# A change to a kernel

A Trainium2 kernel in raw Bass. Each change is traced through the code before it is run; then its result is given, and at the end why.

## The inputs

From the reference program:

~~~python
D_MODEL = 1024
BATCH = 1
SEQ = 1024
DEPTH = 2
DEC_BATCH = 8
DEC_SEQ = 4
PAST_LEN = 4096
PAGE_SIZE = 128
N_MIXERS = 2
HEAD_DIM = 64
A_HEADS = 12
A_KV_HEADS = 4
A_GROUP = A_HEADS // A_KV_HEADS
WINDOW = 128
BLOCK = 128
W_BUF = min(WINDOW, PAST_LEN)
B_WIDTH = 768
B_GROUPS = 4
B_GROUP_DIM = B_WIDTH // B_GROUPS
CHUNK = 128
X_HEADS = 4
X_WIDTH = X_HEADS * HEAD_DIM
N_MEM = 256
D_FF = 2816
CONV_W = 3
N_A = (DEPTH + 1) // 2
N_B = DEPTH // 2
A_Q = A_HEADS * HEAD_DIM
A_KV = A_KV_HEADS * HEAD_DIM
A_IN = A_Q + 2 * A_KV + X_WIDTH
A_OUT = A_Q + X_WIDTH
B_IN = 2 * B_WIDTH + X_WIDTH
B_OUT = B_WIDTH + X_WIDTH
EPS = 1e-6
NEG = -1e30
kernel_name = 'swa_sink_gmlp_chunk_memattn_convffn_step'
~~~

The reference program's inputs, by name, type and shape:

~~~text
x_prompt: float32 [1, 1024, 1024]
x_sample: float32 [8, 4, 1024]
cache_win_k: float32 [1, 8, 128, 4, 64]
cache_win_v: float32 [1, 8, 128, 4, 64]
cache_mem_k: float32 [2, 8, 256, 4, 64]
cache_mem_v: float32 [2, 8, 256, 4, 64]
state_conv: float32 [2, 8, 2, 2816]
mem_prompt: float32 [1, 256, 1024]
norm1_g: float32 [2, 1024]
norm2_g: float32 [2, 1024]
mem_norm_g: float32 [2, 1024]
w_in_a: float32 [1, 1024, 1536]
q_norm_a: float32 [1, 64]
k_norm_a: float32 [1, 64]
sinks_a: float32 [1, 12]
w_out_a: float32 [1, 1024, 1024]
w_in_b: float32 [1, 1024, 1792]
v_norm_b: float32 [1, 768]
w_s_b: float32 [1, 4, 128, 128]
b_s_b: float32 [1, 4, 128]
w_out_b: float32 [1, 1024, 1024]
w_mem_kv: float32 [2, 1024, 512]
xq_norm: float32 [2, 64]
xk_norm: float32 [2, 64]
w_ffn_in: float32 [2, 1024, 5632]
conv_w: float32 [2, 3, 2816]
conv_b: float32 [2, 2816]
w_down: float32 [2, 2816, 1024]
~~~

## The kernel

This version passes the check below. Parts that the changes do not touch are left out, as marked.

~~~python
from contextlib import ExitStack
import concourse.bass as bass
from concourse import mybir
F32 = mybir.dt.float32
F32R = mybir.dt.float32r
ACT = mybir.ActivationFunctionType
ALU = mybir.AluOpType
AX = mybir.AxisListType.X
P = 128
D_MODEL = 1024
KD = D_MODEL // P
SEQ = 1024
# ... lines 13 to 15 left out
T = TS + SEQ
# ... lines 17 to 23 left out
D_FF = 2816
NF = D_FF // P
NG = NF // 2
EPS = 1e-6
N_MEMU = 8
IN_A, IN_B, OUT_U = 12, 14, 8
FFN_UNITS = 3 * NF
R_INA = 0
R_OUTA = R_INA + IN_A
R_INB = R_OUTA + OUT_U
R_OUTB = R_INB + IN_B
S_INA = N_MEMU
S_OUTA = S_INA + IN_A
S_FFN = [S_OUTA + OUT_U, 0]
S_INB = S_FFN[0] + FFN_UNITS
S_OUTB = S_INB + IN_B
S_FFN[1] = S_OUTB + OUT_U
N_STREAM = S_FFN[1] + FFN_UNITS
O_OUTA = S_OUTA
O_INB = O_OUTA + OUT_U
# ... lines 44 to 105 left out
HT, HC = T // 2, T // 4
HK = KD // 2
HB = HK * P
NPAIR = 2 * NG
NPROD = 7
GPAIRS = 2
NGRP = (NG - 1) // GPAIRS
# ... lines 113 to 121 left out
SPILL = {"B11": 0, "T4": 1, "B21": 2, "B22": 3, "T1": 4, "T2": 5, "T3": 6}
DBLOCK = ["T2", "B11", "T1", "T3", "B21", "B22", "T4"]
# ... lines 124 to 132 left out
def down_unit(f):
    return 1 + 6 * (f // 2) + (4 if f // 2 < NG - 1 else 3) + f % 2
# ... lines 135 to 143 left out
def hybrid_step(nc, d, o, slopes):
    ctx = ExitStack()
    with ctx:
# ... lines 147 to 178 left out
        conv_c = put("conv_c", [P, 2, NF, 4])
        state_at = cursor[0]
        state_in = put("state_in", [P, NF, 16])
        state_out_at = cursor[0]
        state_out = put("state_out", [P, NF, 18])
# ... lines 184 to 292 left out
        t2_hi = put("t2_hi", [P, HK, HT], F32R)
# ... lines 294 to 300 left out
        t2_lo = put("t2_lo", [P, HK, HT], F32R)
# ... lines 302 to 310 left out
        t2_f = put("t2_f", [P, HK, HT])
# ... lines 312 to 331 left out
        t_buf = put("t_buf", [P, 3, HT])
# ... lines 333 to 356 left out
        rb = put("rb", [P, T])
# ... lines 358 to 371 left out
        proj = sem("chunks_projected")
# ... lines 373 to 423 left out
        silued, c_scaled = sem("silu_done"), sem("silu_scaled")
        st_copied = sem("conv_state_copied")
        halves_scaled, operand_sum = sem("second_halves_scaled"), sem("operand_sums")
        operand_cut, operand_low = sem("operand_high"), sem("operand_low")
        ffn_landed = [sem(f"ffn_raw_landed{s}") for s in range(3)]
        w_summed, w_cut, w_ready = sem("weight_sums"), sem("weight_block_high"), sem("weight_block_low")
        prod = sem("products_done")
        p1_copied, taken = sem("first_product_copied"), sem("pair_parts_taken")
        a_normed, up_scaled, g_summed = sem("conv_input_normed"), sem("up_multiplied"), sem("g_sums")
        spilled = sem("g_spilled")
        g_landed = [sem(f"g_landed{k}") for k in range(NPROD)]
        g_cut, g_ready = sem("g_high"), sem("g_low")
        added, p1_added = sem("down_parts_added"), sem("first_products_added")
        std_done, std_added = sem("last_down_projected"), sem("last_down_added")
        spill = nc.dram_tensor("g_spill", [NG - 1, P, NPROD, HT], F32).ap()
        flat_hi = w_hi[:, :, :].rearrange("p s n -> p (s n)")
        flat_lo = w_lo[:, :, :].rearrange("p s n -> p (s n)")
        flat_sum = w_sum[:, :, :].rearrange("p s n -> p (s n)")
        def block_of(flat, j):
            if j < NPROD * NPAIR:
                return flat[:, HB * (j % 4):HB * (j % 4 + 1)]
# ... lines 445 to 451 stand in the diff
                return block_of(flat_sum, j)
            at = DB * ["S1", "S2", "S4", "S3"].index(name)
            flat = sums_odd if (pair - NPAIR) % 2 == 1 or pair == NPAIR else sums_even
            return flat[:, at:at + DB].rearrange("p (m n) -> p m n", m=GPAIRS)
        def freed_by(j):
            b = j - NPROD * NPAIR
            return j - 4 if b < 0 else NPROD * NPAIR - 4 + b // 2 if b < 8 else j - 8
        def done(l, j):
            return FFN_PROD * l + j + 1
        def raw_unit(v):
            return (raw[:, 0], raw[:, 1], raw2[:, :])[v % 3]
        def raw_turn(l, v):
            in_two = [u for u in range(2 * NPAIR, 2 * NPAIR + DPAIRS) if u % 3 == v % 3]
            return 16 * ((F_UNITS * l + v) // 3 + 1 + len(in_two) * l + len([u for u in in_two if u <= v]))
        def weight_part(name, v):
            if v < 2 * NPAIR:
                n = v // 2
                a, b = raw_unit(2 * n), raw_unit(2 * n + 1)
# ... lines 470 to 473 left out
        def cut_at(l, name, k):
            at = {"B11": 2 * k, "T1": 2 * k + 1, "T2": 8 + k, "B22": 10, "T3": 11, "B21": 12, "T4": 13}[name]
            return 14 * l + at + 1
        def sum_at(l, name, k):
            at = {"T1": k, "T2": 4 + 3 * k, "T3": 5 + 3 * k if k < 3 else 15, "T4": 6 + 3 * k if k < 3 else 14}[name]
            return 16 * l + at + 1
# ... lines 480 to 495 left out
        def _(sp):
# ... lines 497 to 531 left out
            def load_unit(l, v):
# ... lines 533 to 544 left out
                else:
                    src = d["w"][S_FFN[l] + down_unit(2 * NG - 2 + v - 2 * NPAIR - DPAIRS)]
# ... lines 547 to 553 left out
            def store_g(l, i):
                sp.wait_ge(g_summed, 4 * ((NG - 1) * l + i + 1))
                sp.dma_start(spill[i, :, 0:4, :], c_buf[:, :, :].rearrange("p f (h n) -> p (f h) n", h=2)) \
                    .then_inc(spilled, 16)
                sp.dma_start(spill[i, :, 4:7, :], t_buf[:, :, :]).then_inc(spilled, 16)
# ... lines 559 to 563 left out
            def ffn(l):
# ... lines 565 to 577 left out
                sp.wait_ge(spilled, 32 * ((NG - 1) * l + GPAIRS))
# ... lines 579 to 584 left out
                sp.wait_ge(spilled, 32 * (NG - 1) * (l + 1))
                for g in range(NGRP):
                    for q in range(NOP):
                        if g + 1 < NGRP:
                            if q == 0 and g > 0:
                                sp.wait_ge(prod, done(l, NPROD * (NPAIR + NOP * g) - 1))
                            for k in range(2 * q, min(2 * q + 2, NPROD)):
                                if g == 0 and k == NPROD - 1:
                                    sp.wait_ge(up_scaled, 3 * NG * (l + 1))
# ... lines 594 to 600 left out
            sp.wait_ge(proj, 3 * (R_INA + IN_A))
# ... lines 602 to 623 left out
            sp.wait_ge(proj, 3 * (R_INB + IN_B))
# ... lines 625 to 629 left out
            stream(O_OUTB + 2, O_OUTB + OUT_U, S_OUTB - O_OUTB)
            ffn(1)
        @block.gpsimd
        def _(pool):
            def low(slot, n, hi, lo):
                pool.wait_ge(hi_cut, n + 1)
                pool.tensor_tensor(lo, raw[:, slot], hi.bitcast(F32), ALU.subtract).then_inc(prepped, 1)
# ... lines 637 to 646 left out
            def low_pairs(n0, pairs):
                with pool.Fori(0, pairs) as i:
                    for s in range(2):
                        low_up(2 * i + n0 + s, s, s)
            def low_block(l, j, name, v):
                pool.wait_ge(w_cut, done(l, j))
                whole = sum_of(j, name) if name[0] == "S" else weight_part(name, v)
                pool.tensor_tensor(block_of(flat_lo, j), whole, block_of(flat_hi, j).bitcast(F32), ALU.subtract) \
                    .then_inc(w_ready, 1)
            def slot_free(l, j):
                if j < 4:
                    pool.wait_ge(proj, 3 * ((R_OUTA, R_OUTB)[l] + 7 + j // 2))
                else:
                    pool.wait_ge(prod, done(l, freed_by(j)))
            def sum_block(l, pair, j, name, a, b, op, after=None):
                if pair < NPAIR or pair == NPAIR and name in ("S3", "S4"):
                    slot_free(l, j)
                elif pair == NPAIR:
                    pool.wait_ge(taken, 6 * (NPAIR * (l + 1) - 1))
# ... lines 666 to 672 stand in the diff
            def pair_first(l, n):
                j, v = NPROD * n, 2 * n
                low_block(l, j, "A11", v)
                pool.wait_ge(ffn_landed[(v + 1) % 3], raw_turn(l, v + 1))
                sum_block(l, n, j + 1, "S1", weight_part("A21", v), weight_part("A22", v), ALU.add)
            def pair_middle(l, n):
                j, v = NPROD * n, 2 * n
                sum_block(l, n, j + 2, "S2", weight_part("A11", v), block_of(flat_sum, j + 1), ALU.subtract, after="S1")
                pool.wait_ge(w_summed, sums(l, n, "S2"))
                low_block(l, j + 1, "S1", v)
                sum_block(l, n, j + 3, "S4", weight_part("A12", v), block_of(flat_sum, j + 2), ALU.add)
                pool.wait_ge(w_summed, sums(l, n, "S4"))
                low_block(l, j + 2, "S2", v)
                low_block(l, j + 3, "S4", v)
            def pair_last(l, n):
                j, v = NPROD * n, 2 * n
                sum_block(l, n, j + 4, "S3", weight_part("A21", v), weight_part("A11", v), ALU.subtract)
                low_block(l, j + 4, "S3", v)
                low_block(l, j + 5, "A12", v)
                low_block(l, j + 6, "A22", v)
            def down_weights(l, p):
# ... lines 694 to 698 left out
                sum_block(l, pair, j + DPOS["S2"], "S2", weight_part("A11", v), s1_sum, ALU.subtract, after="S1")
                if p > 0:
                    sum_block(l, pair, j + DPOS["S4"], "S4", weight_part("A12", v), s2_sum, ALU.add, after="S2")
                    sum_block(l, pair, j + DPOS["S3"], "S3", weight_part("A21", v), weight_part("A11", v), ALU.subtract)
# ... lines 703 to 705 left out
                if p == 0:
                    sum_block(l, pair, j + DPOS["S3"], "S3", weight_part("A21", v), weight_part("A11", v), ALU.subtract)
# ... lines 708 to 712 left out
            def low_out_and_add(w, l, o_out):
                for oo in range(KD):
                    if oo + 2 < OUT_U:
# ... lines 716 to 767 left out
            for l in range(2):
                m = mx[l]
                pool.wait_ge(proj, 3 * ((R_INA + IN_A) if l == 0 else (R_INB + IN_B)))
# ... lines 771 to 840 left out
        def _(pe):
# ... lines 842 to 857 left out
            def unit(n, r, slot, w=None, early=None, after=None, cut=None, ws=None, inside=None):
                pe.wait_ge(prepped, n + 1)
                for c in range(NCH):
# ... lines 861 to 863 left out
                    if cut is not None:
                        chunk(slot, slot, c, CUT_ORDER[cut][AHEAD if c == 0 else 0:],
                              lambda k: pe.wait_ge(mx[cut]["o_done"], past(cut, "o_done") + KD * c + CUT_ORDER[cut].index(k) + 1),
                              first=c > 0).then_inc(proj, 1)
                    else:
# ... lines 869 to 873 left out
                        chunk(slot, slot if ws is None else ws, c, range(KD), landed).then_inc(proj, 1)
# ... lines 875 to 923 left out
            def front():
                for q, (u, c) in enumerate(FRONT_X):
# ... lines 926 to 931 left out
                    chunk(u, u, c, range(KD), landed).then_inc(proj, 1)
# ... lines 933 to 1130 left out
            def prompt_attention(l):
# ... lines 1132 to 1154 left out
                def first_outputs():
                    pe.wait_ge(prepped, (O_OUTA, O_OUTB)[l] + 1)
                    pe.wait_ge(m["exped"], 2 * M)
                    pe.wait_ge(freed[0], 3 * ((R_OUTA, R_OUTB)[l] // 2))
# ... lines 1159 to 1274 left out
            def gate_up(l):
                w, r0 = 2 * l + 1, (R_OUTA, R_OUTB)[l]
                operands = [(b11_hi, b11_lo), (t1_hi, t1_lo), (t2_hi, t2_lo), (b22_hi, b22_lo), (t3_hi, t3_lo),
                            (b21_hi, b21_lo), (t4_hi, t4_lo)]
                last_part = [("B11", 3), ("T1", 3), ("T2", 1), ("B22", 0), ("T3", 0), ("B21", 0), ("T4", 0)]
                for n in range(NPAIR):
                    before = 6 * (NPAIR * l + n)
                    for pos in range(NPROD):
                        j = NPROD * n + pos
                        if n == 0:
                            pe.wait_ge(operand_low, cut_at(l, *last_part[pos]))
                            if pos == 0:
                                pe.wait_ge(freed[0], 3 * ((r0 + 6) // 2 + 1))
                            if pos == 1:
                                pe.wait_ge(freed[1], 3 * ((r0 + 7) // 2) + 1)
                            if pos == 2:
                                pe.wait_ge(freed[1], 3 * ((r0 + 7) // 2 + 1))
                        elif pos in (0, 2):
                            pe.wait_ge(taken, before - (1 if pos == 0 else 0))
                        if pos in (3, 4):
                            pe.wait_ge(taken, before + pos - 2)
                        if pos == 5:
                            pe.wait_ge(p1_copied, NPAIR * l + n + 1)
                        if pos == 6:
                            pe.wait_ge(taken, before + 4)
                        pe.wait_ge(w_ready, done(l, j))
                        product(CHAIN[pos], j, operands[pos], range(HK), pos in (0, 1, 2), True)
# ... lines 1302 to 1308 stand in the diff
                ends = 6 * NPAIR * (l + 1)
                for p in range(DPAIRS):
                    g = p // NOP
                    before = NPROD * (DPAIRS * l + p)
                    slots = [down_slot(p), 0, 1, down_slot(p), 0, 1, down_slot(p)]
                    for pos in range(NPROD):
                        j = NPROD * (NPAIR + p) + pos
                        if p % NOP == 0:
                            pe.wait_ge(g_ready, NPROD * (NGRP * l + g) + pos + 1)
                        if pos == 0 and p == 0:
                            pe.wait_ge(silued, NF * (l + 1))
                        if pos == 0 and p == 1:
                            pe.wait_ge(taken, ends)
                        if pos == 0 and p >= 2:
                            pe.wait_ge(added, before - NPROD)
                        if pos in (1, 2):
                            if p == 0:
                                pe.wait_ge(taken, ends - (1 if pos == 1 else 3))
                            else:
# ... lines 1328 to 1332 left out
            def last_down(l):
                parts = NPROD * DPAIRS * (l + 1)
                v = 2 * NPAIR + DPAIRS
                pe.wait_ge(up_scaled, 3 * NG * (l + 1))
# ... lines 1337 to 1358 left out
            for l in range(2):
# ... lines 1360 to 1402 left out
                s0, r0 = (O_OUTA, R_OUTA) if l == 0 else (O_OUTB, R_OUTB)
                for s in range(2):
                    unit(s0 + s, r0 // 2, s, cut=l if s == 0 else None)
                with pe.Fori(1, OUT_U // 2) as i:
# ... lines 1407 to 1410 left out
        def _(act):
            def scopy(out, in_):
                return act.activation(out, in_, ACT.Copy)
            def high_of_unit(n, slot, dst, free=None, turn=None):
# ... lines 1415 to 1419 left out
                scopy(dst, raw[:, slot]).then_inc(hi_cut, 1)
            def high_up(n, r):
                high_of_unit(n, n % 2, w_hi[:, r % 2], (proj, 3 * (r - 1)) if r >= 2 else None)
# ... lines 1423 to 1437 left out
            def front_root(beside):
# ... lines 1439 to 1442 left out
                for c in range(NCH):
                    act.wait_ge(spread, c + 1)
                    scopy(rb[:, c * CH:(c + 1) * CH], ps[:, FRONT_RB[c], 0:CH]).then_inc(rb_taken, 1)
            def load_table(function):
                act.activation(cols[:, 7:8], cols[:, 6:7], function)
            def norm_root_of(w, c):
                act.wait_ge(ssq_sum, NCH * (w - 1) + c + 2)
                act.activation(rb[:, c * CH:(c + 1) * CH], ps[:, norm_bank(w, c), 0:CH], ACT.Sqrt, bias=cols[:, 0:1],
# ... lines 1451 to 1462 left out
            def high_front(n):
                free = None
                if n >= 2:
                    kind, q = FRONT[n - 2]
                    free = (proj, 5 if q == 0 else 3 * (q + 1)) if kind == "in" else (mem_proj, q + 1)
# ... lines 1468 to 1476 left out
            scopy(w_hi[:, 0, 0:D_MODEL // 2], raw[:, 0, 0:D_MODEL // 2]).then_inc(first_hi, 1)
            act.wait_ge(gain_landed, 16)
            for e in range(KD * NCH):
                if e == 2:
                    act.wait_ge(raw_landed[0], 16)
                    scopy(w_hi[:, 0, D_MODEL // 2:], raw[:, 0, D_MODEL // 2:]).then_inc(hi_cut, 1)
                if e == KD:
                    act.wait_ge(raw_landed[1], 16)
                    scopy(w_hi[:, 1, 0:D_MODEL // 2], raw[:, 1, 0:D_MODEL // 2]).then_inc(first_hi, 1)
                    scopy(w_hi[:, 1, D_MODEL // 2:], raw[:, 1, D_MODEL // 2:]).then_inc(hi_cut, 1)
# ... lines 1487 to 1520 left out
            def memory_step(u):
# ... lines 1522 to 1526 left out
                if u in (5, 6):
                    l = u - 5
                    act.wait_ge(mem_vt, l + 1)
                    scopy(mem_v[:, l, :, :], ps[:, 7, :].rearrange("p (k f) -> p k f", k=2)).then_inc(mem_vd, 1)
# ... lines 1531 to 1534 left out
            def sample_step(l, step, a=0):
                m = mx[l]
                ss = s_stat if l == 0 else s_stat1
                def spread_batches(at, n, src):
                    dst = sp_pad[:, at:at + n, :].rearrange("p j (c u r) -> p (j c) u r", c=4, u=4)
                    scopy(dst[:, :, 0:4:3, :], src.rearrange("p (q b r) -> p q b r", b=2, r=16)) \
# ... lines 1541 to 1556 left out
                if step == "new turn":
                    act.wait_ge(m["s_turned"], past(l, "s_turned") + 2)
                    scopy(sp_new[:, :, :], ps[0:TS, 7, 0:384].rearrange("p (j n) -> p j n", j=3)) \
# ... lines 1560 to 1564 left out
                if step == "window values":
                    act.wait_ge(m["s_pv"], past(l, "s_pv") + 1)
                    scopy(s_p[:, 0:2, :].rearrange("p j n -> p (j n)"), ps[:, 7, :]).then_inc(m["s_o_taken"], 1)
                if step == "memory values":
                    act.wait_ge(m["s_pv"], past(l, "s_pv") + (2 if l == 0 else 1))
                    if l == 0:
                        scopy(s_p[:, 2:4, :].rearrange("p j n -> p (j n)"), ps[:, 7, :]).then_inc(m["s_o_taken"], 1)
                    else:
                        scopy(s_p[:, 3, :], ps[:, 7, 256:512]).then_inc(m["s_o_taken"], 1)
            def prompt_attention(l):
# ... lines 1575 to 1595 left out
                def take(n):
# ... lines 1597 to 1605 left out
                    scopy(pt[:, n % 2, b0 * P:4 * P].rearrange("p (b r k) -> p r b k", r=2, k=64),
                          ps[:, 4:6, at + 64 * b0:at + 256].rearrange("p r (b k) -> p r b k", k=64)) \
                        .then_inc(m["pturned_taken"], 1)
                def cut(e):
# ... lines 1610 to 1619 left out
                    scopy(h_hi[:, k, cs], z[:, out_tile(l, k), cs]).then_inc(m["o_cut"], 1)
                def take_values(q):
                    act.wait_ge(m["turned"], q + 1 if q < 2 else q + 2)
                    scopy(v_tok[:, 2 * q:2 * q + 2, :].rearrange("p b n -> p (b n)"), ps[:, 4 + q if q < 2 else 7, :]) \
# ... lines 1624 to 1633 left out
                for it in range(0 if l == 1 else 2, M + 2):
# ... lines 1635 to 1639 left out
                    if l == 0 and it == 2:
                        act.wait_ge(m["turned"], 3)
                        scopy(k_tok[:, :], ps[0:TS, 7, 0:256]).then_inc(m["turned_taken"], 1)
                        scopy(v_tok[0:TS, NB, :], ps[0:TS, 7, 256:512]).then_inc(m["turned_taken"], 1)
# ... lines 1644 to 1653 left out
            def high_block(l, j, name, v):
                if j < 4:
                    act.wait_ge(proj, 3 * ((R_OUTA, R_OUTB)[l] + 7 + j // 2))
                else:
                    act.wait_ge(prod, done(l, freed_by(j)))
                if name[0] == "S":
                    pair = j // NPROD
                    act.wait_ge(w_summed, sums(l, pair, name))
                    whole = sum_of(j, name)
                else:
                    u = v + 1 if v < 2 * NPAIR and name == "A22" else v
                    act.wait_ge(ffn_landed[u % 3], raw_turn(l, u))
                    whole = weight_part(name, v)
                scopy(block_of(flat_hi, j), whole).then_inc(w_cut, 1)
            UP_NAMES = ["A11", "S1", "S2", "S4", "S3", "A12", "A22"]
            DOWN_NAMES = ["S2", "A11", "S1", "S3", "A12", "S4", "A22"]
            def high_weights(l, j):
                n, pos = j // NPROD, j % NPROD
                if n < NPAIR:
                    high_block(l, j, UP_NAMES[pos], 2 * n)
                elif n < NPAIR + DPAIRS:
                    high_block(l, j, DOWN_NAMES[pos], 2 * NPAIR + n - NPAIR)
            def operand_gain(l, k):
# ... lines 1677 to 1682 stand in the diff
                    act.activation(t1_hi[:, k, :], t1_f[:, k, :], ACT.Copy, scale=operand_gain(l, k)).then_inc(operand_cut, 1)
                else:
                    act.activation(b22_f[:, k, :], x[:, oo, HT:], ACT.Copy, scale=operand_gain(l, oo)).then_inc(halves_scaled, 1)
            def whole_of(t):
                return t[:, :, :].rearrange("p k n -> p (k n)")
            def high_g(l, g, k):
                act.wait_ge(g_landed[k], 16 * (NGRP * l + g + 1))
                scopy(g_hi[g % 2][k][:, :, :], g_f[g % 2][k][:, :, :]).then_inc(g_cut, 1)
            def tap2(l, i, s):
                f = 2 * i + s
                act.wait_ge(a_normed, NF * l + f + 1)
                cc = conv_c[:, l, f, :]
                if s == 1:
                    act.wait_ge(silued, NF * l + f)
                act.activation(c_prompt, a_buf[:, s, TS:T], ACT.Identity, bias=cc[:, 3:4], scale=cc[:, 2:3])
                act.activation(c_smp[:, s, :].rearrange("p (b t) -> p b t", b=DEC_BATCH),
                               ss_in[:, s, :].rearrange("p (b t) -> p b t", b=DEC_BATCH)[:, :, 2:6], ACT.Identity,
                               bias=cc[:, 3:4], scale=cc[:, 2:3]).then_inc(c0_done, 1)
            def silu(l, i, s):
                act.wait_ge(conv_done, NF * l + 2 * i + s + 1)
                if s == 0:
                    act.wait_ge(spilled, 32 * ((NG - 1) * l + i))
                act.activation(c_buf[:, s, TS:T], c_prompt, ACT.Silu)
                act.activation(c_buf[:, s, 0:TS], c_smp[:, s, :], ACT.Silu).then_inc(silued, 1)
            def copy_first(l, n):
                act.wait_ge(prod, done(l, NPROD * n))
                if n == 1:
                    act.wait_ge(ssq_sum, NCH * (2 * l + 1) + 1)
                if n >= 2:
                    act.wait_ge(taken, 6 * (NPAIR * l + n - 1))
                scopy(halves_of(first_of(n)), chain_banks(0)).then_inc(p1_copied, 1)
# ... lines 1714 to 1721 stand in the diff
                high_weights(l, 3)
                scopy(whole_of(b22_hi), whole_of(b22_f)).then_inc(operand_cut, 1)
                for n in range(NPAIR):
                    i, up = n // 2, n % 2
                    for pos in range(NPROD):
                        j = NPROD * n + pos
                        if pos == 0:
                            copy_first(l, n)
                        if n == 0 and pos == 0:
                            act.wait_ge(operand_sum, sum_at(l, "T3", 3))
                            scopy(whole_of(t3_hi), whole_of(t3_f)).then_inc(operand_cut, 1)
                        if n == 0 and pos == 1:
                            for k in range(HK):
                                act.activation(b21_f[:, k, :], x[:, HK + k, 0:HT], ACT.Copy, scale=operand_gain(l, HK + k)) \
                                    .then_inc(halves_scaled, 1)
                            act.wait_ge(halves_scaled, 2 * HK * (l + 1))
                            scopy(whole_of(b21_hi), whole_of(b21_f)).then_inc(operand_cut, 1)
                        if n == 0 and pos == 2:
                            act.wait_ge(operand_sum, sum_at(l, "T4", 3))
                            scopy(whole_of(t4_hi), whole_of(t4_f)).then_inc(operand_cut, 1)
                        if j + 4 < NPROD * NPAIR:
                            high_weights(l, j + 4)
                        else:
                            b = 2 * (j + 4 - NPROD * NPAIR)
                            if pos == 5:
                                silu(l, i, 1)
                            high_g(l, 0, b // 2)
                            high_weights(l, NPROD * NPAIR + b)
                            high_weights(l, NPROD * NPAIR + b + 1)
# ... lines 1751 to 1757 stand in the diff
                        if up and pos == 1:
                            silu(l, i, 0)
                            tap2(l, i, 1)
                        if up and pos == 5 and n < NPAIR - 1:
                            silu(l, i, 1)
                for p in range(DPAIRS):
# ... lines 1764 to 1774 stand in the diff
                if l == 0 and u < 2:
                    act.wait_ge(first_scaled, u + 1)
                else:
                    act.wait_ge(freed[u % 2], 3 * (r // 2) + 3)
                if l == 1 and t < 12 and u < IN_B - 1:
                    act.activation(z[:, t, :], z[:, t, :], ACT.Gelu).then_inc(m["gelud"], 1)
                if t in stat_tiles(l):
                    slot = u % 2
                    if l == 1 and t < 12:
                        act.wait_ge(m["gelud"], u - 1)
                    if l == 0 and u >= 2:
                        act.wait_ge(m["z_stat"], u - 1)
                    if l == 1 and u >= 2:
                        slot = 0 if u == 2 else 1
                        act.wait_ge(m["z_normed"], NCH if u == 2 else 2 * NCH)
                        if u >= 4:
                            act.wait_ge(m["z_sq_added"], u - 3)
                    zs = z_sq if l == 0 else z_sq1
# ... lines 1793 to 1799 left out
            for l in range(2):
# ... lines 1801 to 1807 left out
                for n, (kind, u) in enumerate(FRONT if l == 0 else [("in", v) for v in range(IN_B)]):
# ... lines 1809 to 1832 left out
                    if l == 0:
                        if u == 5:
                            act.wait_ge(sel_t_doubled, 16 * 9)
                            scopy(sel_r[:, :, :], sel_t[:, 0:SEL_ALL, :]).then_inc(sel_cut, 1)
# ... lines 1837 to 1854 left out
                if l == 1:
                    for n in range(NB + 1):
# ... lines 1857 to 1860 left out
                        scopy(vn_tok[0:w, n % 2, :], banks(6 * (n % 2), 2, 768)[0:w]).then_inc(m["gate_taken"], 1)
# ... lines 1862 to 1866 left out
                if l == 1:
                    act.wait_ge(conv_done, NF)
# ... lines 1869 to 1871 left out
                o0, r0 = (O_OUTA, R_OUTA) if l == 0 else (O_OUTB, R_OUTB)
                act.wait_ge(outs, 16 * n_out[0])
                for oo in range(KD):
                    if oo + 2 < OUT_U:
                        high_up(o0 + oo + 2, r0 + oo + 2)
                    else:
                        high_weights(l, oo + 2 - OUT_U)
# ... lines 1879 to 1897 left out
                act.wait_ge(st_copied, NF * (l + 1))
# ... lines 1899 to 1913 left out
        def _(dve):
            TT, TSC, STT = dve.tensor_tensor, dve.tensor_scalar, dve.scalar_tensor_tensor
            def low_of_h(w, e):
# ... lines 1917 to 1920 left out
                STT(out=h_lo[:, k, cs], in0=x[:, k, cs], scalar=gain[:, g_i, k:k + 1], in1=h_hi[:, k, cs].bitcast(F32),
                    op0=ALU.mult, op1=ALU.subtract).then_inc(h_ready, 1)
            def norm_rstd(w):
# ... lines 1924 to 1927 left out
                for c in range(NCH):
                    cs = slice(c * CH, (c + 1) * CH)
                    dve.wait_ge(rooted, NCH * (w - 1) + c + 2)
                    dve.reciprocal(rb[:, cs], rb[:, cs]).then_inc(rb_taken, 1)
            def low_of_mem(l):
                for k in range(KD):
                    dve.wait_ge(mem_hc, KD * l + k + 1)
                    STT(out=hm_lo[:, k, :], in0=mem_x[:, k, :], scalar=gain[:, 4 + l, k:k + 1],
                        in1=hm_hi[:, k, :].bitcast(F32), op0=ALU.mult, op1=ALU.subtract).then_inc(mem_hr, 1)
            def add_mem_squares(ks):
                for k in ks:
# ... lines 1939 to 1941 left out
                    TT(mem_ssq[:, :], mem_ssq[:, :], mem_sq[:, k % 2, :], ALU.add).then_inc(mem_add, 1)
# ... lines 1943 to 1945 left out
            def take_mem(r):
# ... lines 1947 to 1950 left out
                TT(dst[:, 2 * l + q % 2, :], ps[:, 3 * ((u + 1) % 2) + r % 2, 0:N_MEM], mem_rb[:, :], ALU.mult) \
                    .then_inc(mem_taken, 1)
            def low_front(n):
                dve.wait_ge(hi_cut, n + 1)
                TT(w_lo[:, n % 2], raw[:, n % 2], w_hi[:, n % 2].bitcast(F32), ALU.subtract).then_inc(prepped, 1)
            def take_first(q):
                u, c = FRONT_X[q]
                dve.wait_ge(proj, q + 1)
                dve.tensor_copy(z_sq[:, u, c * CH:(c + 1) * CH], ps[:, 3 * u + c, 0:CH]).then_inc(freed[u], 1)
            def first_half(u):
                half = slice(0, D_MODEL // 2)
                dve.wait_ge(first_hi, u + 1)
                TT(w_lo[:, u, half], raw[:, u, half], w_hi[:, u, half].bitcast(F32), ALU.subtract).then_inc(first_lo, 1)
            def second_half(u):
                half = slice(D_MODEL // 2, D_MODEL)
                dve.wait_ge(hi_cut, u + 1)
                TT(w_lo[:, u, half], raw[:, u, half], w_hi[:, u, half].bitcast(F32), ALU.subtract).then_inc(prepped, 1)
# ... lines 1968 to 1978 left out
            def add_x_squares(ks):
                for k in ks:
# ... lines 1981 to 1983 left out
                    TT(x_sq[0][:, 0, :], x_sq[0][:, 0, :], x_sq[k // 4][:, k % 4, :], ALU.add).then_inc(added_x, 1)
# ... lines 1985 to 2021 left out
            def sample_step(l, step, a=0):
# ... lines 2023 to 2033 left out
                if step == "window top":
# ... lines 2035 to 2038 left out
                    TT(ss[:, 1, 0:3], ss[:, 0, 0:3], nsink_s[:, :], ALU.min).then_inc(m["s_biased"], 1)
                    dve.wait_ge(m["s_biased"], 5)
                    TT(ss[:, 3, 0:3], ss[:, 1, 0:3], nsink_s[:, :], ALU.subtract).then_inc(m["s_max"], 1)
# ... lines 2042 to 2045 left out
                if step == "window sums":
                    dve.wait_ge(m["s_exped"], past(l, "s_exped") + 1)
                    TT(ss[:, 0, 0:3], ss[:, 2, 0:3], ss[:, 4, 0:3], ALU.add).then_inc(m["s_recip"], 1)
# ... lines 2049 to 2084 left out
            def prompt_attention(l):
# ... lines 2086 to 2138 left out
                def low(e):
# ... lines 2140 to 2142 left out
                    TT(h_lo[:, k, cs], z[:, out_tile(l, k), cs], h_hi[:, k, cs].bitcast(F32), ALU.subtract) \
                        .then_inc(m["o_done"], 1)
                def gate():
                    def bias(q, w):
# ... lines 2147 to 2151 left out
                        TT(mv, src, (bb4 if q == 0 else bb)[:, :, :], ALU.add).then_inc(m["gate_biased"], 1)
                    def multiply(q, w):
# ... lines 2154 to 2157 left out
                        TT(zz, mv, zz, ALU.mult).then_inc(m["gate_mult"], 1)
# ... lines 2159 to 2197 left out
                    if it >= M:
                        for e in range(4 * (it - M), min(4 * (it - M) + 4, 7)):
                            low(e)
                for e in range(7, KD * NCH):
                    low(e)
            def early_operands(l, oo):
                g_k, k = gain[:, 2 + l, oo % HK:oo % HK + 1], oo % HK
                r0 = (R_OUTA, R_OUTB)[l]
                if oo < HK:
                    if oo == 0:
                        dve.wait_ge(operand_cut, cut_at(l, "B11", 0))
                    dve.wait_ge(freed[oo % 2], 3 * ((r0 + oo) // 2 + 1))
                    TT(t1_f[:, k, :], x[:, k, HT:], x[:, k, 0:HT], ALU.subtract).then_inc(operand_sum, 1)
                    TT(t2_f[:, k, :], x[:, k, HT:], x[:, k, 0:HT], ALU.subtract)
                    dve.wait_ge(operand_cut, cut_at(l, "B11", k))
                    STT(out=b11_lo[:, k, :], in0=x[:, k, 0:HT], scalar=g_k, in1=b11_hi[:, k, :].bitcast(F32),
                        op0=ALU.mult, op1=ALU.subtract).then_inc(operand_low, 1)
                    dve.wait_ge(operand_cut, cut_at(l, "T1", k))
# ... lines 2216 to 2221 stand in the diff
                    if oo == KD - 1:
                        low_t2(l)
                    STT(out=t3_f[:, k, :], in0=x[:, k, HT:], scalar=g_k, in1=b22_f[:, k, :], op0=ALU.mult,
                        op1=ALU.subtract).then_inc(operand_sum, 1)
                    if oo < KD - 1:
                        add_t4(l, k)
            def add_t4(l, k):
                dve.wait_ge(operand_sum, sum_at(l, "T2", k))
# ... lines 2230 to 2237 stand in the diff
                TT(t2_lo[:, 3, :], t2_f[:, 3, :], t2_hi[:, 3, :].bitcast(F32), ALU.subtract).then_inc(operand_low, 1)
            def whole_of(t):
                return t[:, :, :].rearrange("p k n -> p (k n)")
            def low_operand(l, name, lo, whole, hi):
                dve.wait_ge(operand_cut, cut_at(l, name, 0))
                TT(whole_of(lo), whole_of(whole), whole_of(hi).bitcast(F32), ALU.subtract).then_inc(operand_low, 1)
            def low_g(l, g, k):
                dve.wait_ge(g_cut, NPROD * (NGRP * l + g) + k + 1)
                TT(g_lo[g % 2][k][:, :, :], g_f[g % 2][k][:, :, :], g_hi[g % 2][k][:, :, :].bitcast(F32), ALU.subtract) \
                    .then_inc(g_ready, 1)
            def norm_rstd_of(w, c):
                cs = slice(c * CH, (c + 1) * CH)
                dve.wait_ge(rooted, NCH * (w - 1) + c + 2)
                dve.reciprocal(rb[:, cs], rb[:, cs]).then_inc(rb_taken, 1)
            def ffn(l):
                by_batch = lambda ap: ap.rearrange("p (b t) -> p b t", b=DEC_BATCH)
                first, second = slice(0, HT), slice(HT, T)
                w = 2 * l + 1
                def parts_taken(n, e):
                    dve.wait_ge(taken, 6 * (NPAIR * l + n) + e)
                def product_done(n, pos):
                    dve.wait_ge(prod, done(l, NPROD * n + pos))
                def p1_plus(n, slot, out):
                    dve.wait_ge(p1_copied, NPAIR * l + n + 1)
                    TT(halves_of(out), chain_banks(slot), halves_of(first_of(n)), ALU.add).then_inc(taken, 1)
                def plus(slot, out):
                    TT(halves_of(out), chain_banks(slot), halves_of(out), ALU.add).then_inc(taken, 1)
                def norm_second(n, s):
                    dve.wait_ge(rb_taken, NCH * (w + 1))
                    TT(a_buf[:, s, second], a_buf[:, s, second], rb[:, second], ALU.mult)
# ... lines 2268 to 2273 left out
                def finish_a(n, i):
                    parts_taken(n, 5)
                    dve.tensor_copy(by_batch(ss_in[:, 0, :])[:, :, 2:6], by_batch(a_buf[:, 0, 0:TS])).then_inc(a_normed, 1)
                    dve.wait_ge(a_normed, NF * l + 2 * i + 1)
                    state(i, 0)
                def finish_b(n, i):
                    parts_taken(n, 6)
                    TT(by_batch(ss_in[:, 1, :])[:, :, 2:6], by_batch(a_buf[:, 1, 0:TS]), by_batch(rb[:, 0:TS]), ALU.mult)
                    TT(a_buf[:, 1, TS:HT], a_buf[:, 1, TS:HT], rb[:, TS:HT], ALU.mult).then_inc(a_normed, 1)
                    dve.wait_ge(a_normed, NF * l + 2 * i + 2)
                    state(i, 1)
                def tap(i, s, back):
                    f = 2 * i + s
                    cc = conv_c[:, l, f, :]
                    if back == 1:
                        dve.wait_ge(c0_done, NF * l + f + 1)
                    else:
                        dve.wait_ge(conv1, 2 * (NF * l + f) + 1)
# ... lines 2292 to 2294 left out
                    if back == 1:
                        ins.then_inc(conv1, 1)
                        dve.wait_ge(a_pre, NF * l + f + 1)
                    else:
                        dve.wait_ge(conv1, 2 * (NF * l + f) + 2)
# ... lines 2300 to 2303 left out
                def scale(i, s):
                    dve.wait_ge(silued, NF * l + 2 * i + s + 1)
                    TT(c_buf[:, s], c_buf[:, s], rb[:, :], ALU.mult).then_inc(c_scaled, 1)
                def times_up(n, i, s, half, t, e):
                    parts_taken(n, e)
                    out = g_last if i == NG - 1 else c_buf
                    TT(out[:, s, half], c_buf[:, s, half], t_buf[:, t, :], ALU.mult).then_inc(up_scaled, 1)
                def g_sum(i, t):
                    made = 4 * ((NG - 1) * l + i)
                    if t == 0:
                        dve.wait_ge(up_scaled, 3 * (NG * l + i + 1))
                        TT(t_buf[:, 0, :], c_buf[:, 0, second], c_buf[:, 0, first], ALU.subtract).then_inc(g_summed, 1)
                    if t == 1:
                        TT(t_buf[:, 2, :], c_buf[:, 0, second], c_buf[:, 1, second], ALU.subtract).then_inc(g_summed, 1)
                    if t == 2:
                        dve.wait_ge(g_summed, made + 1)
                        TT(t_buf[:, 1, :], t_buf[:, 0, :], c_buf[:, 1, second], ALU.subtract).then_inc(g_summed, 1)
                    if t == 3:
                        dve.wait_ge(g_summed, made + 3)
                        TT(c_buf[:, 0, second], c_buf[:, 1, first], t_buf[:, 1, :], ALU.add).then_inc(g_summed, 1)
                def gate_pair(i):
                    n = 2 * i
                    if i > 0:
                        times_up(n - 1, i - 1, 0, second, 0, 3)
                        times_up(n - 1, i - 1, 1, second, 1, 4)
                    product_done(n, 1)
                    p1_plus(n, 1, a_buf[:, 1, second])
                    if i > 0:
                        times_up(n - 1, i - 1, 1, first, 2, 6)
                    else:
                        low_operand(l, "B22", b22_lo, b22_f, b22_hi)
                    product_done(n, 2)
                    p1_plus(n, 2, a_buf[:, 0, second])
                    if i > 0:
                        g_sum(i - 1, 0)
                        g_sum(i - 1, 1)
                    else:
                        low_operand(l, "T3", t3_lo, t3_f, t3_hi)
                    product_done(n, 3)
                    parts_taken(n, 2)
                    plus(1, a_buf[:, 0, second])
# ... lines 2345 to 2358 stand in the diff
                        norm_rstd_of(w, 0)
                        norm_rstd_of(w, 1)
                    product_done(n, 5)
                    dve.wait_ge(rb_taken, NCH * w + 2)
                    TT(halves_of(a_buf[:, 0, first]), chain_banks(0), halves_of(rb[:, first]), ALU.mult).then_inc(taken, 1)
                    if i == 0:
                        norm_rstd_of(w, 2)
                        norm_second(n, 0)
                        norm_second(n, 1)
                    finish_a(n, i)
                    product_done(n, 6)
                    p1_plus(n, 2, a_buf[:, 1, first])
                def up_pair(i):
                    n = 2 * i + 1
                    finish_b(n - 1, i)
                    tap(i, 0, 1)
                    tap(i, 0, 2)
                    product_done(n, 1)
                    dve.wait_ge(spilled, 32 * ((NG - 1) * l + i))
                    p1_plus(n, 1, t_buf[:, 1, :])
                    product_done(n, 2)
                    p1_plus(n, 2, t_buf[:, 0, :])
                    tap(i, 1, 1)
                    product_done(n, 3)
                    parts_taken(n, 2)
                    plus(1, t_buf[:, 0, :])
                    tap(i, 1, 2)
                    product_done(n, 4)
                    plus(2, t_buf[:, 1, :])
                    if i == NG - 1:
# ... lines 2389 to 2391 left out
                    dve.wait_ge(c_scaled, NF * l + 2 * i + 1)
                    out = g_last if i == NG - 1 else c_buf
                    TT(halves_of(out[:, 0, first]), chain_banks(0), halves_of(c_buf[:, 0, first]), ALU.mult).then_inc(taken, 1)
                    if i == NG - 1:
                        low_g(l, 0, 1)
                    product_done(n, 6)
                    p1_plus(n, 2, t_buf[:, 2, :])
                    scale(i, 1)
                    if i == NG - 1:
                        low_g(l, 0, 2)
                        low_g(l, 0, 3)
                    dve.wait_ge(c_scaled, NF * l + 2 * i + 2)
                def down_pair(p):
# ... lines 2405 to 2410 left out
                    for pos in range(NPROD):
# ... lines 2412 to 2420 left out
                        else:
                            TT(halves_of(outs_[pos]), halves_of(outs_[pos]), chain_banks(slots[pos]), ALU.add).then_inc(added, 1)
                        if g == NGRP - 1 and 2 <= pos <= 4:
                            dve.wait_ge(added, before + (2 if pos == 2 else pos))
                            out = (x[:, b, first], x[:, a, second], x[:, b, second])[pos - 2]
                            TT(out, out, acc1[:, q, :], ALU.add).then_inc(p1_added, 1)
                        if p == 0 and pos < 3:
                            low_g(l, 0, 4 + pos)
                        if (p, pos) in LAST_UP:
                            t = LAST_UP.index((p, pos))
                            times_up(NPAIR - 1, NG - 1, (0, 1, 1)[t], (second, second, first)[t], t, (3, 4, 6)[t])
                        if g + 1 < NGRP and (q, pos) in G_AT:
                            low_g(l, g + 1, G_AT.index((q, pos)))
                def add_last(q):
# ... lines 2435 to 2437 left out
                    TT(xx, xx, ps[:, std_bank(q), 0:CH], ALU.add).then_inc(std_added, 1)
                dve.wait_ge(operand_sum, sum_at(l, "T3", 3))
                for i in range(NG):
# ... lines 2441 to 2453 left out
            for l in range(2):
# ... lines 2455 to 2465 left out
                for n, (kind, u) in enumerate(FRONT if l == 0 else [("in", v) for v in range(IN_B)]):
                    if kind == "mem":
                        take_mem(u)
                        if n == 4:
                            dve.wait_ge(rb_taken, NCH)
                            for v in range(2):
                                TT(z[:, unit_tiles(0)[v], :], z_sq[:, v, :], rb[:, :], ALU.mult).then_inc(first_scaled, 1)
# ... lines 2473 to 2479 left out
                    for c in range(NCH):
# ... lines 2481 to 2484 left out
                        dve.wait_ge(proj, 3 * (r0 + u) + c + 1)
# ... lines 2486 to 2488 left out
                        TT(z[:, unit_tiles(l)[u], cs], ps[:, 3 * (u % 2) + c, 0:CH], rb[:, cs], ALU.mult) \
# ... lines 2490 to 2500 left out
                    if l == 1 and 4 <= u < 9:
# ... lines 2502 to 2504 left out
                        TT(z_sq1[:, 0, :], z_sq1[:, 0, :], z_sq1[:, 1, :], ALU.add).then_inc(m["z_sq_added"], 1)
# ... lines 2506 to 2528 left out
                r0 = R_OUTA if l == 0 else R_OUTB
                def add_out(oo, c):
                    dve.wait_ge(proj, 3 * (r0 + oo) + c + 1)
                    xx = x[:, oo, c * CH:(c + 1) * CH]
                    TT(xx, xx, ps[:, 3 * (oo % 2) + c, 0:CH], ALU.add).then_inc(freed[oo % 2], 1)
# ... lines 2534 to 2538 left out
def kernel(**inputs):
# ... lines 2540 to 2558 left out
    for l in range(2):
# ... lines 2560 to 2563 left out
        down = list(a["w_down"][l].reshape(NF, P, D_MODEL))
        stream.append(gate[0])
        for g in range(NG):
            stream += [up[2 * g], gate[2 * g + 1], up[2 * g + 1]]
            if g < NG - 1:
# ... lines 2569 to 2613 left out
    arrays = {
# ... lines 2615 to 2629 left out
        "state": a["state_conv"].reshape(2, DEC_BATCH * 2, NF, P).transpose(0, 3, 2, 1),
# ... lines 2631 to 2637 left out
    out_shapes = {
        "y": (P, KD, T), "win_k_s": (DEC_BATCH, BLOCK, 256), "win_v_s": (DEC_BATCH, BLOCK, 256),
        "win_k_p": (P, 2, BLOCK), "win_v_p": (P, 2, BLOCK), "chunk_p": (P, 6, BLOCK), "chunk_s": (P, 6, TS),
        "mem_k": (P, 4, N_MEM), "mem_v": (P, 4, N_MEM), "state": (2, P, NF, 18),
# ... lines 2642 to 2663 left out
~~~

## The check

Each version is built for the chip and then run in the instruction-level simulator with its race detector on. The run must end, and the outputs must be finite and agree with the reference within bounds. A version can fail by a data race, a semaphore race, a deadlock, NaN or inf, wrong values, a read of memory that it has not written, or a refusal by the build. The simulator fills memory that was never written with NaN and refuses most reads of bytes that still belong to an earlier tile.

## Change 1, to the kernel above

~~~diff
--- before.py
+++ after.py
@@ -445,7 +445,7 @@
             at = DB * ((j - NPROD * NPAIR + 4) % 8)
             return flat[:, at:at + DB].rearrange("p (m n) -> p m n", m=GPAIRS)
         sums_odd = s1[:, :, :].rearrange("p s n -> p (s n)")
-        sums_even = t_buf[:, :, :].rearrange("p s n -> p (s n)")
+        sums_even = rb[:, :]
         def sum_of(j, name):
             pair = j // NPROD
             if pair < NPAIR or pair == NPAIR and name in ("S3", "S4"):
@@ -666,7 +666,7 @@
                 if pair == NPAIR + 1:
                     pool.wait_ge(taken, 6 * NPAIR * (l + 1))
                 if pair == NPAIR + 2:
-                    pool.wait_ge(up_scaled, 3 * NG * (l + 1))
+                    pool.wait_ge(c_scaled, NF * (l + 1))
                 if after is not None:
                     pool.wait_ge(w_summed, sums(l, pair, after))
                 pool.tensor_tensor(sum_of(j, name), a, b, op).then_inc(w_summed, 1)
@@ -1302,7 +1302,7 @@
                         if n == 0 and pos == 2:
                             norm_mean(w, 0)
                             norm_mean(w, 1)
-                        if n == 0 and pos == 4:
+                        if n == 0 and pos == 5:
                             pe.wait_ge(rooted, NCH * (w - 1) + 2)
                             norm_mean(w, 2)
             def down(l):
@@ -1677,6 +1677,10 @@
                 return gain[:, 2 + l, k:k + 1]
             def early_operands(l, oo):
                 k = oo % HK
+                if oo == KD - 1:
+                    act.wait_ge(proj, 3 * ((R_OUTA, R_OUTB)[l] + OUT_U))
+                    act.wait_ge(operand_sum, sum_at(l, "T2", 2))
+                    scopy(t2_hi[:, 0:3, :], t2_f[:, 0:3, :]).then_inc(operand_cut, 1)
                 if oo < HK:
                     act.activation(b11_hi[:, k, :], x[:, k, 0:HT], ACT.Copy, scale=operand_gain(l, k)).then_inc(operand_cut, 1)
                     act.wait_ge(operand_sum, sum_at(l, "T1", k))
@@ -1714,8 +1718,6 @@
             def ffn(l):
                 w = 2 * l + 1
                 act.wait_ge(halves_scaled, 2 * HK * l + HK)
-                act.wait_ge(operand_sum, sum_at(l, "T2", 2))
-                scopy(t2_hi[:, 0:3, :], t2_f[:, 0:3, :]).then_inc(operand_cut, 1)
                 act.wait_ge(operand_sum, sum_at(l, "T2", 3))
                 scopy(t2_hi[:, 3, :], t2_f[:, 3, :]).then_inc(operand_cut, 1)
                 high_weights(l, 2)
@@ -1751,7 +1753,7 @@
                         if n == 0 and pos == 3:
                             norm_root_of(w, 0)
                             norm_root_of(w, 1)
-                        if n == 0 and pos == 4:
+                        if n == 0 and pos == 6:
                             norm_root_of(w, 2)
                         if not up and pos == 5:
                             tap2(l, i, 0)
@@ -1764,11 +1766,11 @@
                     g, q = p // NOP, p % NOP
                     for pos in range(NPROD):
                         j = NPROD * (NPAIR + p) + pos
-                        high_weights(l, j + 8)
                         if p == 0 and pos < 3:
                             high_g(l, 0, 4 + pos)
                         if g + 1 < NGRP and (q, pos) in G_AT:
                             high_g(l, g + 1, G_AT.index((q, pos)))
+                        high_weights(l, j + 8)
             def mixer_square(l, u):
                 m = mx[l]
                 r, t = (R_INA, R_INB)[l] + u, unit_tiles(l)[u]
@@ -2216,6 +2218,11 @@
                     STT(out=t1_lo[:, k, :], in0=t1_f[:, k, :], scalar=g_k, in1=t1_hi[:, k, :].bitcast(F32),
                         op0=ALU.mult, op1=ALU.subtract).then_inc(operand_low, 1)
                 else:
+                    if oo == KD - 1:
+                        dve.wait_ge(operand_cut, cut_at(l, "T2", 0))
+                        dve.wait_ge(operand_sum, sum_at(l, "T4", 2))
+                        TT(t2_lo[:, 0:3, :], t2_f[:, 0:3, :], t2_hi[:, 0:3, :].bitcast(F32), ALU.subtract) \
+                            .then_inc(operand_low, 1)
                     dve.wait_ge(halves_scaled, 2 * HK * l + k + 1)
                     STT(out=t2_f[:, k, :], in0=t2_f[:, k, :], scalar=g_k, in1=b22_f[:, k, :], op0=ALU.mult,
                         op1=ALU.subtract).then_inc(operand_sum, 1)
@@ -2230,8 +2237,6 @@
                 STT(out=t4_f[:, k, :], in0=x[:, HK + k, 0:HT], scalar=gain[:, 2 + l, HK + k:HK + k + 1],
                     in1=t2_f[:, k, :], op0=ALU.mult, op1=ALU.add).then_inc(operand_sum, 1)
             def low_t2(l):
-                dve.wait_ge(operand_cut, cut_at(l, "T2", 0))
-                TT(t2_lo[:, 0:3, :], t2_f[:, 0:3, :], t2_hi[:, 0:3, :].bitcast(F32), ALU.subtract).then_inc(operand_low, 1)
                 add_t4(l, HK - 1)
                 dve.wait_ge(operand_sum, sum_at(l, "T4", 3))
                 dve.wait_ge(operand_cut, cut_at(l, "T2", 1))
@@ -2345,14 +2350,13 @@
                     if i > 0:
                         g_sum(i - 1, 2)
                         g_sum(i - 1, 3)
-                        parts_taken(n, 3)
-                        norm_second(n, 0)
                     else:
                         low_operand(l, "B21", b21_lo, b21_f, b21_hi)
                     product_done(n, 4)
                     plus(2, a_buf[:, 1, second])
                     if i > 0:
                         parts_taken(n, 4)
+                        norm_second(n, 0)
                         norm_second(n, 1)
                     else:
                         low_operand(l, "T4", t4_lo, t4_f, t4_hi)
~~~

### Trace

1. The diff in order.
 - `sums_even` moves from `t_buf` to `rb[:, :]`.
 - Pool, pair NPAIR+2: the wait on `up_scaled` 3*NG*(l+1) becomes `c_scaled` NF*(l+1).
 - PE `gate_up`: `norm_mean(w, 2)` and its `rooted` wait go from pos 4 to pos 5 of n = 0.
 - ACT `early_operands`: at oo = 7 a `proj` wait, an `operand_sum` wait and the cut of `t2_hi[:, 0:3]` are added.
 - ACT `ffn`: the same cut and its `operand_sum` wait are removed.
 - ACT `ffn`: `norm_root_of(w, 2)` goes from pos 4 to pos 6 of n = 0.
 - ACT down loop: `high_weights(l, j + 8)` goes behind the `high_g` calls.
 - DVE `early_operands`/`low_t2`: the low part of `t2` for k 0..2 moves earlier, with an added wait on T4 of k = 2.
 - DVE `gate_pair`, i > 0: `norm_second(n, 0)` goes from after product 3 to after product 4, and `parts_taken(n, 3)` is dropped.

2. Size of the new sums buffer. The low half is `block_of(...)` with `at:at + DB`, eight blocks over `w_hi` of 2*1024 columns, so DB = 256. `sum_of` reaches at most 3*256 + 256 = 1024 columns. `rb` is [P, T], and T = TS + 1024 is larger with TS = 32. It fits, in F32, and Pool and ACT may both access SBUF.

3. Does anyone still read `rb` when Pool writes it? `sums_even` is first used at pair NPAIR+2, since pair NPAIR takes `sums_odd`. The FFN readers are `norm_rstd_of` (in place), `norm_second`, the multiply by `rb[:, first]` at product 5, `finish_b` and `scale`. `scale(i, s)` is called for 2*NG = 22 = NF halves, and the last one, `scale(NG-1, 1)`, comes after every other reader in DVE order. `c_scaled` therefore reaches NF*(l+1) exactly there, and the DVE queue is strict FIFO. The next writer of `rb` is the following norm's root, which waits `ssq_sum`. That sum rests on x after the down additions, which follow all products and so all cuts of the sums. This place closes.

4. The earlier `t2` cut. ACT at oo = 7 waits `proj` 3*(R_OUT+8), the end of the last output unit, so the readers of storage under `t2_hi` have finished. `operand_sum` for T2, k = 2 is index 4+6 = 10, value 11, produced by DVE at oo = 6. The cut is number 8 in its layer: four B11 and four T1 precede it, and `cut_at(l, "T2", 0)` = 14*l + 9 agrees. DVE at oo = 7 waits that value, then T4 of k = 2 (index 12, value 13), which `add_t4(l, 2)` made at oo = 6. ACT then scales `b22_f` and DVE goes on to T2 of k = 3. ACT needs nothing from DVE's oo = 7 operands before the cut. No cycle here, and `operand_low` keeps its order.

5. The moved ACT cut in the down loop. `high_g(l, 0, 4 + pos)` waits `g_landed`. For k = 6 of group 0 SP waits `up_scaled` 3*NG*(l+1), which DVE completes through `LAST_UP` in its down positions. The LAST_UP list is left out, so the exact positions are not judged. The suspicion stays open at this place, and the following hunks are met before it in the program anyway.

6. The root of chunk 2: does anything need it before ACT's pos 6? ACT's loop for n = 0 (i = 0, up = 0), in order:
 - pos 3: `high_weights(l, 7)`, `norm_root_of(w, 0)`, `norm_root_of(w, 1)`.
 - pos 4: `high_weights(l, 8)`, nothing more now.
 - pos 5: `high_weights(l, 9)`, then `if not up and pos == 5: tap2(l, i, 0)`.
 - pos 6: `high_weights(l, 10)`, then `norm_root_of(w, 2)`.
`tap2(0, 0, 0)` begins with `act.wait_ge(a_normed, NF * l + f + 1)`, with l = 0 and f = 0: `a_normed` >= 1.

7. Who raises `a_normed` to 1? Only `finish_a` and `finish_b` increment it in the printed lines. The first is `finish_a(0, 0)` in `gate_pair(0)`. DVE order there: `product_done(n, 5)`, the `rb_taken` wait, the multiply by `rb[:, first]`, then under `if i == 0:` `norm_rstd_of(w, 2)`, `norm_second(n, 0)`, `norm_second(n, 1)`, and only then `finish_a(n, i)`.

8. What does `norm_rstd_of(w, 2)` wait for? `dve.wait_ge(rooted, NCH * (w - 1) + c + 2)` with w = 1, c = 2: `rooted` >= 4. By the same formula the root of chunk 0 gives 2 (PE's own wait `NCH * (w - 1) + 2` matches) and chunk 1 gives 3. The value 4 belongs to chunk 2's root, issued by ACT at pos 6.

9. Is there another way out? ACT takes its instructions in program order and its queue is strict FIFO, so the root behind the `tap2` wait is not reached. DVE is in order too, so `finish_a` cannot overtake the reciprocal. The ring is: ACT waits `a_normed` 1; DVE holds it until `rooted` is 4; `rooted` 4 sits behind ACT's wait. Before the change the root stood at pos 4, ahead of pos 5's `tap2`, so the ring was open. PE's move to pos 5 adds nothing: product 5 completes and `norm_mean(w, 2)` is issued after `rooted` 2, which pos 3 already gave.

10. Remaining place: `norm_second(n, 0)` for i > 0 touches `a_buf[:, 0, second]`, last written by `plus(1, ...)` (part 3). It now sits behind `parts_taken(n, 4)`, and 4 implies 3 on the cumulative `taken`. `finish_a` still follows it. This closes.

11. Weighing: the storage moves and the earlier `t2` cut are ordered. The ring of steps 6 to 9 arises in the first FFN, first pair, whatever the timing, and no data fault was found ahead of it. The forecast is that ACT and DVE stop against each other there, with PE, Pool and SP soon waiting behind them.

Verdict before the run: it deadlocks (chance of passing: 3 in 100).

### Result

The version deadlocked.

~~~text
DeadlockException: Deadlock detected!
simulate(): machine quiescent with 17 timeline(s) still parked — deadlock:
  core 0 I-1289: parked on SemWait { wait: SyncWait { sync_type: semaphore, id: 234, ant_name: Some("weight_block_high"), wait_mode: sem_ge_imm, wait_value: Some(11), wait_reg: None }, receive_overhead_ns: 35 }
  core 0 I-21555: parked on SemWait { wait: SyncWait { sync_type: semaphore, id: 239, ant_name: Some("conv_input_normed"), wait_mode: sem_ge_imm, wait_value: Some(1), wait_reg: None }, receive_overhead_ns: 8 }
  core 0 I-25510: parked on SemWait { wait: SyncWait { sync_type: semaphore, id: 126, ant_name: Some("roots_written"), wait_mode: sem_ge_imm, wait_value: Some(4), wait_reg: None }, receive_overhead_ns: 7 }
[cut]
~~~

## Trying a fix

Steps 6 to 9 hold. The cut message shows the ring: `conv_input_normed` 1 is ACT's `tap2` wait, `roots_written` 4 is DVE's in `norm_rstd_of`. Pool's `weight_block_high` 11 only follows. Chunk 2's root must precede `tap2`; pos 5 does that and keeps PE's later mean.

~~~diff
--- before.py
+++ after.py
@@ -1754,5 +1754,5 @@
                             norm_root_of(w, 0)
                             norm_root_of(w, 1)
-                        if n == 0 and pos == 6:
+                        if n == 0 and pos == 5:
                             norm_root_of(w, 2)
                         if not up and pos == 5:
~~~

At pos 5 the root stands in front of `tap2`. Its wait is `ssq_sum` 4, which PE supplies with `norm_mean(w, 2)` behind product 5, needing of the roots only `rooted` 2. DVE can then finish the reciprocal and raise `a_normed`. The patch changes no count or storage. The remaining risk is a hidden fault later on: `rb` as sums buffer, or the earlier `high_g` in the down loop, whose `G_AT` and `LAST_UP` are left out. Chance of passing: 86 in 100.

The patched version passed the check.

The run confirms that the ring is gone and that the simulator finds no second fault; the patched version was not run on a chip. The patch cures the fault. It gives up one of the two positions by which the root had moved, and every other hunk stays, none of them tested alone. Moving `tap2(l, i, 0)` to pos 6, behind the root, would also open this ring, but was not run.

## Why change 1 failed

The deciding rule is each engine's program order, read from the code: a wait must not stand ahead of an instruction on the same queue that the awaited increment needs, directly or through other engines. Before the change, the root's place at pos 4 kept it ahead of `tap2`. The PSUM page of the Trainium skill says that ScalarE and VectorE queues are strict FIFO, so a chip would hang too (not run).

The trace in hindsight. The trace's forecast was right, and steps 6 to 9 decided it.

Step 5 most likely names the wrong group. SP's wait on `up_scaled` under `if g == 0 and k == NPROD - 1:` stands inside `if g + 1 < NGRP:`, so it most likely guards the load of group 1; the load itself is left out. `LAST_UP` and `G_AT` are left out too, so the moved `high_g` rests on the run.

Some closings also rest on left-out lines. In step 4, which storage lies under `t2_hi` and `t2_lo` is not printed. In step 3, the calls of `scale(i, 0)` are not printed, so the 22 calls are inferred from the waits. The lines in which `norm_root_of` raises `rooted` and `norm_mean` raises `ssq_sum` are left out as well; step 8 and the try infer these increments from the waits, and both runs agree with that.

The patched version keeps the moves of steps 2 to 5 and 10, so in the simulator these doubts end without a fault.

To carry over. When an instruction moves later on one in-order queue, list every wait that it now stands behind and check whether the increment that meets that wait depends, directly or through other engines, on the moved instruction. Compare positions trip by trip, down to the order of the `if` lines.
